# A change to a kernel

A Trainium2 kernel in raw Bass. Each change is traced through the code before it is run; then its result is given, and at the end why.

## The inputs

From the reference program:

~~~python
D_MODEL = 1024
BATCH = 1
SEQ = 256
DEPTH = 2
GRID_W = 64
CTX_LEN = 256
N_BRANCH = 4
BR_W = 512
A_HEADS = 4
A_DQK = 64
A_DV = 2 * A_DQK
A_QBLOCK = 128
ROPE_BASE = 10000.0
HY_W = BR_W
HY_ORDER = 2
HY_SHORT = 3
HY_BANDS = 16
HY_EMB = 1 + 2 * HY_BANDS
HY_HID = 64
HY_MIN_DECAY = math.log(1e-2) / 1.5
HY_MAX_DECAY = math.log(1e-2) / 0.3
FN_W = BR_W
FN_GROUPS = 4
DN_HEADS = 4
DN_DK = 128
DN_DV = 128
DN_SHORT = 3
DN_CHUNK = 64
D_FF = 4 * D_MODEL
EPS = 1e-6
OFF_AQ = 0
OFF_AK = OFF_AQ + A_HEADS * 2 * A_DQK
OFF_AV = OFF_AK + A_HEADS * 2 * A_DQK
OFF_HY = OFF_AV + A_HEADS * A_DV
OFF_FN = OFF_HY + (HY_ORDER + 1) * HY_W
OFF_DN = OFF_FN + FN_W
OFF_DZ = OFF_DN + DN_HEADS * (2 * DN_DK + DN_DV)
OFF_DA = OFF_DZ + DN_HEADS * DN_DV
OFF_DB = OFF_DA + 2 * DN_HEADS
N_IN = OFF_DB + 2 * DN_HEADS
kernel_name = 'hybrid_diffattn_hyena_fnet_gdn_dit'
F32 = jnp.float32
~~~

The reference program's inputs, by name, type and shape:

~~~text
x: float32 [1, 256, 1024]
c: float32 [1, 1024]
ctx: float32 [1, 256, 1024]
c_ctx: float32 [1024]
w_ada: float32 [2, 1024, 6144]
b_ada: float32 [2, 6144]
norm1: float32 [2, 1024]
norm2: float32 [2, 1024]
w_in: float32 [2, 1024, 5648]
attn_qk_gain: float32 [2, 2, 64]
attn_lambda: float32 [2, 4, 64]
attn_subln: float32 [2, 128]
hy_conv: float32 [2, 3, 1536]
hy_w1: float32 [2, 33, 64]
hy_b1: float32 [2, 64]
hy_freq: float32 [2, 2, 64]
hy_w2: float32 [2, 64, 64]
hy_b2: float32 [2, 64]
hy_w3: float32 [2, 64, 2048]
hy_bias: float32 [2, 2, 512]
dn_conv: float32 [2, 3, 1536]
dn_a_log: float32 [2, 2, 4]
dn_dt_bias: float32 [2, 2, 4]
dn_norm: float32 [2, 128]
w_gate: float32 [2, 4, 1024, 1024]
w_branch: float32 [2, 4, 512, 1024]
w_o: float32 [2, 1024, 1024]
w_mlp1: float32 [2, 1024, 4096]
w_mlp2: float32 [2, 4096, 1024]
~~~

## The kernel

This version passes the check below. Parts that the changes do not touch are left out, as marked.

~~~python
import math
from contextlib import ExitStack
import numpy as np
import concourse.bass as bass
from concourse import mybir
F32 = mybir.dt.float32
F32R = mybir.dt.float32r
ALU = mybir.AluOpType
ACT = mybir.ActivationFunctionType
AX = mybir.AxisListType.X
P = 128
D = 1024
KD = D // P
L = 256
T = 2 * L
# ... lines 16 to 20 left out
N_BRANCH = 4
# ... lines 22 to 25 left out
STRIP = 256
KS = 4
RAW = 4
RING = 2
UNITS = 4
WORK = 4
MODS = 48
ATT, HY, FN, DN = range(N_BRANCH)
TABLE = {}
def constant_table():
    parts = []
# ... lines 37 to 96 left out
def build(nc, x, c, ctx, c_ctx, w_ada, b_ada, norm1, norm2, w_in, attn_qk_gain, attn_lambda, attn_subln,
# ... lines 98 to 100 left out
    with es:
# ... lines 102 to 106 left out
        xT = sb("xT", [P, KD, T])
# ... lines 108 to 114 left out
        rstd = sb("rstd", [P, T])
        rows_of[1] = rstd[:, 0:2 * P].rearrange("p (a c) -> p a c", a=2)
        tmp = sb("tmp", [P, 2, T])
# ... lines 118 to 162 left out
        ident, ones = const("ident"), const("ones")
        gates_T = rstd[0:16, :]
        eps, one = const("eps"), const("one")
        psum = es.enter_context(nc.psum_tensor("psum", [P, 8, 512], F32))
        unit_bank = [psum[:, b, :] for b in range(UNITS)]
        work_bank = [psum[:, UNITS + b, :] for b in range(WORK)]
# ... lines 169 to 179 left out
        HN = [carve((KD, T), at=8192), y[:, ATT:HY + 1].rearrange("p n h t -> p (n h) t")]
# ... lines 181 to 196 left out
        t64 = tmp[:].rearrange("p a t -> p (a t)").rearrange("p (g b c) -> p g b c", g=16, b=2)
# ... lines 198 to 235 left out
        vm_banks = []
# ... lines 237 to 241 left out
        O_STAT, QK_STAT, LAM, MAXC, SUMC, HYC = 416, 448, 560, 580, 600, 620
# ... lines 243 to 256 left out
        def its_before(li, e):
            return 8 * li + (e if li < DEPTH - 1 else e - 4)
        def vm_row_chunk(ph, i):
# ... lines 260 to 265 stand in the diff
                return "hn_dve", (0 if n == 0 else 4 + 5 * (n - 1)) + (k // 2 + 1 if n == 0 or k == 0 else
                                                                       2 if k == 1 else k // 2 + 2)
            return "hn_pool", (0 if n == 0 else 4 + 3 * (n - 1)) + (k // 2 + 1 if n == 0 else k // 2)
        def dn_toks(li, blk):
            return toks(li) if blk < 4 else slice(0, T)
# ... lines 271 to 313 left out
        filled = sem("filled")
        work_free = [sem(f"work_free{b}") for b in range(WORK)]
        act_step, dve_step, pool_step = sem("act_step"), sem("dve_step"), sem("pool_step")
# ... lines 317 to 329 stand in the diff
        dnames = "vb_ready kdec_ready r_ready S_ready vn_copied o_added".split()
        SD = {n: [sem(f"{n}{d}") for d in range(2)] for n in dnames}
        counts = {}
# ... lines 333 to 337 left out
        def signals(eng, ins, s):
            k = (str(eng.engine), s.name)
            counts[k] = counts.get(k, 0) + 1
            ins.then_inc(s, 1)
# ... lines 342 to 344 left out
        first_strip, first_unit, first_mark = {}, {}, {}
# ... lines 346 to 369 left out
        def streams(li):
            return range(2) if li < DEPTH - 1 else range(1, 2)
# ... lines 372 to 431 left out
        def add_mods(li, groups, units=1):
# ... lines 433 to 437 left out
        for li in range(DEPTH):
# ... lines 439 to 458 left out
        for at, n in enumerate(load_order):
# ... lines 460 to 476 left out
        fill_at = {}
        @block.tensor
        def _(pe):
            n_fill = [0]
            n_unit = [0]
            n_strip = [0]
            def fill(key):
                n = n_fill[0]
                n_fill[0] += 1
                fill_at[key] = n
                if n >= WORK:
                    pe.wait_ge(work_free[n % WORK], n // WORK)
                return work_bank[n % WORK]
# ... lines 490 to 506 left out
            def mm(o_, a, b, start=True, stop=True):
                return nc.tensor.matmul(o_, a, b, start=start, stop=stop)
            def mm3(o_, a, b, first, last, shared=False):
                for i, (p_, q_) in enumerate(((0, 0), (1, 0), (0, 1))):
                    m = nc.tensor.matmul(o_, a(p_), b(q_), start=first and i == 0, stop=last and i == 2,
                                         skip_group_check=shared)
                return m
# ... lines 514 to 518 left out
            def feature_strips(key, li, act, after=None, between=None, part_ready=None):
                assert first_strip[key, li] == n_strip[0] and first_unit[key, li] == n_unit[0]
                n_blocks = {"dn": 12, "wo": 8}[key]
                for s_ in range(n_blocks // 2):
                    banks = [unit(), unit()]
                    tk = toks(li) if key != "dn" else dn_toks(li, BLK[2 * s_])
                    for kh in range(2):
# ... lines 526 to 531 left out
                        for cb in range(2):
                            m = block_products(banks[cb], w, cb, act(tk), KS * kh, kh, 2, tk)
                            if kh or cb:
                                m.then_inc(unit_done, 1)
                            if kh and after:
                                after(2 * s_ + cb)
                            if between:
# ... lines 539 to 548 stand in the diff
                s_, kh, cb = i // 4, i // 2 % 2, i % 2
                if kh == 0 and cb == 0:
                    fn_banks[:] = [unit(), unit()]
                if cb == 0:
                    fn_w[0] = strip()
                m = block_products(fn_banks[cb], fn_w[0], cb, h_part(toks(li)), KS * kh, kh, 2, toks(li))
# ... lines 555 to 561 stand in the diff
            def token_strip(key, li, j):
                tl = token_tiles(li, key)
                assert tok_strip[key, li, j] == n_strip[0]
# ... lines 565 to 568 left out
                for i, m_ in enumerate(tl):
# ... lines 570 to 602 left out
            def filter_angles(i):
                if i == 0:
                    pe.wait_ge(hyf_loaded, FILTER_SMALL)
                    b = fill(("f1",))
                    mm(b[:, 0:L], f_w1[0:HY_EMB, :], f_feats[0:HY_EMB, :]).then_inc(filled, 1)
                else:
                    pe.wait_ge(S["hyf_sin"], 1)
                    b = fill(("f2",))
                    mm(b[:, 0:L], f_w2, f_s).then_inc(filled, 1)
            def filter_taps(li, n):
                half = slice(HY_HID * li, HY_HID * (li + 1))
                if li + n == 0:
                    pe.wait_ge(S["hyf_sin"], 2)
# ... lines 616 to 621 left out
            def filter_scale(li, n):
                pe.wait_ge(S["hyf_taps"], 2 * li + n + 1)
# ... lines 624 to 668 left out
                        filter_nyquist(0, 0)
                mod_turn(0, FIRST_MODS - 1)
                filter_scale(0, 1)
            def norm(li, which):
                tk = toks(li) if which else slice(0, T)
# ... lines 674 to 685 stand in the diff
                    b = fill(("gates", li))
                    for k in range(KD):
                        m = mm3(b[0:16, :], lambda p_: wab_hl[:, p_, k, :], lambda q_: hhl[:, q_, k, :],
                                k == 0, k == KD - 1)
# ... lines 690 to 697 left out
                def sum_of_squares(p_):
                    pe.wait_ge(S["block_sq"], li * 4 + p_ - 3)
                    b = fill(("ss", li, p_))
                    mm(b[:, dn_toks(li, BLK[p_])], ones, sq_slot(li, p_)).then_inc(filled, 1)
# ... lines 702 to 840 left out
                def turned_products():
                    pe.wait_ge(S["y64_ready"], li + 1)
# ... lines 843 to 851 left out
                def plain_products():
                    b = fill(("V64", li))
                    for st in range(4):
                        for h in range(HEADS):
                            i = HEADS * st + h
                            for d in range(2):
                                _, hi, lo = pairs(d)[d]
                                hs, ls = slice(B * hi, B * hi + B), slice(B * lo, B * lo + B)
                                m = mm(b[hs, B * i:B * i + B], y64[ls, i, :], t_of(d, st, h)[ls, :])
                    m.then_inc(filled, 1)
                def halves(nm, a, r):
                    for half in range(2):
                        b = fill((nm, li, half))
                        for i in range(8):
                            for d in range(2):
                                g = 8 * half + i
                                m = mm(b[64 * d:64 * d + 64, 64 * i:64 * i + 64], a(d, g), r(d, g))
# ... lines 869 to 883 stand in the diff
                    halves("M128", lambda d, g: t64[near[d], g, :, :].rearrange("p b c -> p (b c)"),
                           lambda d, g: y128[near[d], g, :])
                def state_read(st):
                    for nm, a in (("KS", k_of), ("qS", q_of)):
                        for d in range(2):
                            m_ = MT[d][st]
                            if nm == "KS":
                                pe.wait_ge(SD["S_ready"][d], 3 * li + st)
                            if nm == "KS" or reads_out(li, m_):
                                b = fill((nm, li, st, d))
                                heads(b, a(m_), head_of(dS[:, d, :]))
                def new_values(st):
                    for d in range(2):
                        if st:
                            pe.wait_ge(SD["r_ready"][d], 3 * li + st)
                        else:
                            pe.wait_ge(SD["vb_ready"][d], 4 * li + 1)
                            pe.wait_ge(S["u_act" if d else "u_dve"], 2 * li + 2)
# ... lines 902 to 946 left out
            def att(li):
# ... lines 948 to 951 left out
                for i, m_ in enumerate(tiles(li)):
                    pe.wait_ge(S["o_normed"], onum(li, DN, i))
# ... lines 954 to 974 left out
                def scores(u):
                    m_, h = units[u]
                    nk = keys_of(m_)
                    for cc in range(2):
                        b = fill(("s", li, m_, h, cc))
                        sl = slice(64 * cc, 64 * cc + 64)
# ... lines 981 to 1063 left out
            def hyena(li):
# ... lines 1065 to 1069 left out
                ss = list(streams(li))
# ... lines 1071 to 1098 left out
                for i, m_ in enumerate(tiles(li)):
                    pe.wait_ge(S["z_ready"], hyz(li, 1, m_ // 2) + 1)
                    b = fill(("yh", li, m_))
                    turn(b, [HYB["u2"][:, m_, h * P:(h + 1) * P] for h in range(HEADS)]).then_inc(filled, 1)
            def fn_channels(li):
                pe.wait_ge(fnw_loaded, 16 * (li + 1))
                pe.wait_ge(S["fn_u"], 4 * (li + 1))
# ... lines 1106 to 1112 left out
            def fnet(li, gs):
                for s in streams(li):
                    for g in gs:
                        pe.wait_ge(S["fn_v"], fnn(li, s, g) + 1)
# ... lines 1117 to 1128 left out
            def merge(li):
# ... lines 1130 to 1134 left out
                with pe.Fori(0, N_BRANCH) as n:
                    for i in range(12):
# ... lines 1137 to 1147 left out
                        else:
                            if i == 4:
                                pe.wait_ge(S["ysplit"], N_BRANCH * li + 1 + n)
                            for cb in range(2):
                                g = 2 * (j - 4) + cb
                                pe.wait_ge(unit_free[g], (u0 + 8 * jj) // UNITS + 1 + n * 4)
                                block_products(unit_bank[g], w, cb, lambda q_, k: y_hl[:, q_, k, tk], 0, 0, 1, tk)\
                                    .then_inc(unit_done, 1)
# ... lines 1156 to 1162 stand in the diff
                    assert s0 == n_strip[0] and u0 == n_unit[0]
                    n_strip[0] += 16
                    n_unit[0] += 16
                    if li == 0 and hf == 0:
                        vm_banks[:] = [work_bank[(n_fill[0] + a) % WORK] for a in (1, 2)]
                    with pe.Fori(0, 4) as i:
                        for e in range(2):
                            for cb in range(2):
                                pe.wait_ge(unit_free[2 * e + cb], u0 // UNITS + i)
                            for kh in range(2):
                                if li == 0 and e and kh:
# ... lines 1174 to 1211 left out
            def vm_turn(n, i):
                pe.wait_ge(S["vm_copied"], n + 1 + i)
                pe.wait_ge(S["vm_cols"], n + 1 + i)
                nc.tensor.transpose(vm_banks[1][:, 0:P], vm_row, ident).then_inc(S["vm_turned"], 1)
            def leave():
                for i in range(4):
# ... lines 1218 to 1220 left out
                    turn(b, [xT[:, 4 * half + k, m_ * P:(m_ + 1) * P] for k in range(4)]).then_inc(filled, 1)
# ... lines 1222 to 1234 left out
        def filled_bank(eng, key):
            n = fill_at[key]
            eng.wait_ge(filled, n + 1)
            return work_bank[n % WORK]
        def give_fill(eng, key):
            eng.sem_inc(work_free[fill_at[key] % WORK], 1)
# ... lines 1241 to 1257 left out
        def split_lo(eng, n, i=0, step=0):
            r = split_no[n] % RING
            for h in range(2):
                ks = slice(KS // 2 * h, KS // 2 * (h + 1))
                eng.wait_ge(S["hi_ready"], 2 * split_no[n] + h + 1 + i * (2 * step))
                ins = eng.tensor_tensor(whl[:, r, 1, ks], raw_of(n)[:, ks], whl[:, r, 0, ks].bitcast(F32),
# ... lines 1264 to 1266 left out
        def hi_ahead(act, n):
            if split_no[n] + RING < len(split_strips):
                split_hi(act, split_strips[split_no[n] + RING], done=strip_end[n])
        def lo_ahead(eng, n):
            if split_no[n] + RING < len(split_strips):
                split_lo(eng, split_strips[split_no[n] + RING])
# ... lines 1273 to 1290 left out
        def square(eng, cb, li, hf, e, i):
# ... lines 1292 to 1294 left out
            hi, lo = (a_hl[:, o_, bass.ds(i * 4 + g, 1), tk].rearrange("p a t -> p (a t)") for o_ in range(2))
# ... lines 1296 to 1310 left out
        def scale_and_turn(eng, step, li, which, tl, scratch, ready):
            for m_ in tl:
# ... lines 1313 to 1320 left out
                else:
# ... lines 1322 to 1327 left out
                    for dst, a, b in ((q4[0], xa, ca), (q4[1], xb, sb), (q4[2], xb, cb), (q4[3], xa, sa)):
                        ins = eng.tensor_tensor(dst, a, b, ALU.mult)
                    step(ins)
                    eng.tensor_tensor(xa, q4[0], q4[1], ALU.subtract)
                    ins = eng.tensor_tensor(xb, q4[2], q4[3], ALU.add)
# ... lines 1333 to 1441 left out
        def _(act):
            def step(ins, s_=act_step):
                link(act, ins, s_)
            def f(o_, i_, fn, **kw):
                return nc.scalar.activation(o_, i_, fn, **kw)
            def copy(o_, i_):
                return nc.scalar.copy(o_, i_)
            def log_exp_tables():
                nc.scalar.preload_act_table_set("natural_log_exp_and_others")
            def rsqrt(o_, i_, n, s_, done=None, after=None):
                step(f(o_, i_, ACT.Ln, bias=eps[0:o_.shape[0]], scale=1.0 / n))
                if after:
                    after()
                step(f(o_, o_, ACT.Exp, scale=-0.5), s_)
            def load_filter():
# ... lines 1457 to 1463 left out
                act.wait_ge(S["hyf_clear"], 1)
# ... lines 1465 to 1472 left out
            def filter_sine(i):
                act.wait_ge(S["hyf_arg"], i + 1)
                step(f(f_s, f_arg, ACT.Sin), S["hyf_sin"])
            def filter_taps(li, n):
                act.wait_ge(S["hyf_sums"], 2 * li + n + 1)
# ... lines 1478 to 1501 left out
            def mod_row(li, g):
                n = first_strip[("mod", g), li]
                if in_work_bank(li, g):
                    act.wait_ge(filled, fill_at["mg", li, g] + 1)
                else:
                    act.wait_ge(unit_done, strip_end[n + 1])
                if g and in_work_bank(li, g - 1):
                    act.wait_ge(filled, fill_at["mod", li, g - 1] + 1)
                elif g:
                    act.wait_ge(S["mod_turned"], turned_in_unit(li, g - 1))
                if in_work_bank(li, g):
                    step(copy(modrow, work_bank[fill_at["mg", li, g] % WORK][:, 0:STRIP]), S["modrow_ready"])
                    give_fill(act, ("mg", li, g))
                else:
                    u = first_unit[("mod", g), li]
                    step(copy(modrow, unit_bank[u % UNITS][:, 0:STRIP]), S["modrow_ready"])
            def norm(li, which):
                tk = toks(li) if which else slice(0, T)
                n = 2 * li + which
                hn = HN[n > 0]
# ... lines 1522 to 1541 stand in the diff
                    ins.then_inc(S["hhi_ready"], 1)
                if li and which == 0:
                    act.wait_ge(S["vm_turned"], 16)
                    src = vm_banks[1][:, 0:P].rearrange("p (q m) -> p q m", q=4)[:, :, 0]
                    copy(mod[:, 1, 44:48, 1], src).then_inc(S["vm_cols"], 1)
# ... lines 1547 to 1549 left out
            def dn(li):
# ... lines 1551 to 1557 left out
                def root(p_):
                    b = filled_bank(act, ("ss", li, p_))
                    rsqrt(sq_slot(li, p_), b[:, dn_toks(li, BLK[p_])], 1, S["block_rstd"],
                          after=lambda: give_fill(act, ("ss", li, p_)))
# ... lines 1562 to 1612 left out
                def u_diagonal():
                    act.wait_ge(S["u_cleared"], li + 1)
                    act.wait_ge(S["solved"], 2 * li + 1)
                    for q in range(4):
                        qs = slice(B * q, B * q + B)
                        signals(act, f(dnU_g[qs, 16:32, qs], inv_n[qs, 16:32, :], ACT.Identity, scale=-1.0),
                                S["udiag_act"])
                def t_diagonal():
                    act.wait_ge(S["solved"], 2 * li + 2)
                    for d, half in enumerate((slice(0, 64), slice(64, 128))):
# ... lines 1623 to 1629 stand in the diff
                        d, hi, lo = pairs(a)[1]
                        ls = slice(B * lo, B * lo + B)
                        signals(act, f(dnU_g[ls, 16:32, B * hi:B * hi + B], b[ls], ACT.Identity, scale=-1.0),
# ... lines 1633 to 1640 stand in the diff
                    give_fill(act, ("Y128", li, 1))
                def u_128():
                    for half in range(2):
                        b = filled_bank(act, ("M128", li, half)).rearrange("p (g c) -> p g c", g=8)
                        signals(act, f(dnU_g[64:128, 16 + 8 * half:24 + 8 * half, 0:64], b[64:128], ACT.Identity,
                                       scale=-1.0), S["u_act"])
# ... lines 1647 to 1668 left out
                        step(copy(qk_tile(li, 1, u), b), S["token_copied"])
# ... lines 1670 to 1847 left out
            def stat_root(li, i, v, n):
                if i is not None:
                    act.wait_ge(S["stat_ready"], stat_at(li, i))
                rsqrt(v, v, n, S["stat_root"])
            def turned(li, nm, br, gain=None):
                for m_ in tiles(li):
                    b = filled_bank(act, (nm, li, m_))
                    dst = y[:, br, :, m_ * P:(m_ + 1) * P]
# ... lines 1856 to 1862 stand in the diff
                    act.dma_start(xT[:, 0:4, 0:L], hy_table[:, 1024:2048].rearrange("p (k c) -> p k c", k=4))\
                       .then_inc(hyt_loaded, 16)
                else:
                    act.dma_start(hy_tab[:, 0:1024], hy_table[:, 1024:2048]).then_inc(hyt_loaded, 16)
                if li == 0:
                    token_units("ak", li, a_qk[:, 1], ACT.Copy,
                                half_way=lambda: stat_root(li, "q", sm(QK_STAT, 32), 64))
                    lambda_exps()
                    stat_root(li, "k", sm(QK_STAT + 32, 32), 64)
# ... lines 1872 to 1892 left out
                def filters_loaded():
                    act.wait_ge(spectra_kept, 16 * DEPTH)
                    act.wait_ge(filled, fill_at["qkT", li, 1, HEADS - 1] + 1)
# ... lines 1896 to 1911 left out
                def o_scaled(m_):
                    b = filled_bank(act, ("o", li, m_))
                    act.wait_ge(S["inverse_ready"], (0 if li == 0 else NT - 2) + m_ + 1)
                    for h in range(HEADS):
                        ins = f(a_o[:, m_, h * P:(h + 1) * P], b[:, h * P:(h + 1) * P], ACT.Identity,
                                scale=exp_inverse(m_, h))
# ... lines 1918 to 1924 left out
                for u, (m_, h) in enumerate(units):
# ... lines 1926 to 1931 left out
                    for cc in range(2):
                        act.wait_ge(S["max_ready"], 2 * n + cc + 1)
                        b = filled_bank(act, ("s", li, m_, h, cc))
                        par = 2 * (n % 2) + cc
                        step(f(a_P[:, h % 2, cc, 0:nk * P], b[:, 0:nk * P], ACT.Exp, scale=q_scale(m_, h, cc),
                               bias=small[:, MAXC + 8 + par:MAXC + 9 + par],
# ... lines 1938 to 1964 left out
            def fn_copy(li, g):
                tk = toks(li)
                b = unit_bank_of(act, "fn", li, g)
                if g == 0:
                    act.wait_ge(S["zf_ready"], 2 * (hyz(li, 0, 1) + 1))
                step(copy(fn_u_[:, g, tk], b[:, tk]), S["fn_u"])
                give_unit(act, "fn", li, g)
            def hyena(li):
                act.dma_start(HYB["K1"].rearrange("p a b -> p (a b)"), spectra[li, :, 5 * BR_W:10 * BR_W])\
                   .then_inc(hyw1_loaded, 16)
                n0 = first_strip["fn", li]
                ss = list(streams(li))
# ... lines 1977 to 1991 left out
                act.wait_ge(filled, fill_at["ya", li, NT - 1] + 1)
# ... lines 1993 to 2017 left out
                turned(li, "yh", HY)
            def fnet(li, gs):
# ... lines 2020 to 2026 stand in the diff
                enter(act, ph(li, 1))
                s0, u0, m0 = strip_loop("merge", li)
                ends = [strip_end[s0 + i] - m0 for i in range(12)]
                nc.scalar.preload_act_table(ACT.Sigmoid)
                def acc_his(blocks):
                    for i in blocks:
                        act.wait_ge(S["acc_added"], 34 * li + 2 + 8 * (N_BRANCH - 1) + i + 1)
                        copy(acc_hl[:, 0, i, tk], m_acc[:, i, tk]).then_inc(S["acc_hi"], 1)
# ... lines 2035 to 2055 left out
            def vm_copy(n, i):
                act.wait_ge(S["vm_summed"], n + 2 + i)
                copy(vm_row, vm_banks[0][:, 0:P]).then_inc(S["vm_copied"], 1)
            def vm_columns(ph, i):
# ... lines 2060 to 2062 left out
                copy(mod[:, 1, bass.ds(i * 4 + 4 * c0, 4), s_], src).then_inc(S["vm_cols"], 1)
            def mlp(li):
                tk = toks(li)
                for hf in range(2):
                    s0, u0, m0 = strip_loop(("mlp1", hf), li)
                    r0 = 16 * (2 * li + hf)
                    with act.Fori(0, 4) as i:
                        for e in range(2):
# ... lines 2071 to 2074 left out
                            for cb in range(2):
                                g = 2 * e + cb
                                act.wait_ge(mlp_ready[cb], r0 // 2 + e + 1 + i * 2)
                                f(tmp[:, cb, tk], unit_bank[g][:, tk], ACT.Relu).then_inc(S["relu_ready"], 1)
# ... lines 2079 to 2099 left out
            def wo(li):
# ... lines 2101 to 2125 left out
        def _(dve):
            V = nc.vector
            def step(ins, s_=dve_step):
                link(dve, ins, s_)
# ... lines 2130 to 2220 left out
            def mod_cols(li, g):
# ... lines 2222 to 2226 left out
                parts = b[:, 0:STRIP].rearrange("p (f k s) -> p f s k", f=2, k=4)[:, :, 0:2, :]
# ... lines 2228 to 2234 left out
            def amps(li, w):
                ss = slice(1, 2) if li and w else slice(0, 2)
# ... lines 2237 to 2242 left out
            def vm_sums(ph, i, step_, j):
                s_, _ = vm_row_chunk(ph, 0)
                dve.wait_ge(vm_loaded[j], 64 * ph + 16 + i * (16 * step_))
                for k2 in range(2):
# ... lines 2247 to 2250 left out
                    else:
# ... lines 2252 to 2254 left out
                        ins = V.scalar_tensor_tensor(vm_acc if k == 7 else vm_part, w, c_, vm_part, MUL, ADD)
                    ins.then_inc(S["vm_step"], 1)
            def norm(li, which):
# ... lines 2258 to 2265 stand in the diff
                        dve.wait_ge(S[nm], count)
                        dve.wait_ge(S["hhi_ready"], KD * nn + k + 1)
                        for s_ in ss:
                            sl = slice(s_ * L, (s_ + 1) * L)
                            ins = V.scalar_tensor_tensor(hhl[:, 1, k, sl], hn[:, k, sl],
# ... lines 2271 to 2276 stand in the diff
                        ins = V.tensor_tensor(hn[:, k, tk], hn[:, k, tk], rstd[:, tk], MUL)
                    for s_ in ss if nn == 0 else ():
                        sl = slice(s_ * L, (s_ + 1) * L)
# ... lines 2280 to 2292 stand in the diff
                low(2, 3)
                scaled(6)
                low(4, 5, 6, 7)
                dve.wait_ge(S["h_ready"], KD * (nn + 1))
                if nn == 0:
# ... lines 2298 to 2330 left out
            def dn(li):
# ... lines 2332 to 2378 left out
                def key_matrix(m_):
                    b = filled_bank(dve, ("kk", li, m_))
                    for d in range(2):
# ... lines 2382 to 2384 left out
                        for h in range(HEADS):
                            hs = slice(h * P, (h + 1) * P)
                            ins = V.scalar_tensor_tensor(dnA[:, u, hs], b[:, hs], col(BR2, m_, d, h), dnI[:, u, hs],
# ... lines 2388 to 2416 left out
                def y_64():
                    b = filled_bank(dve, ("Y64", li)).rearrange("p (g c) -> p g c", g=16)
                    cp(y64, b, S["y64_ready"])
                    give_fill(dve, ("Y64", li))
                def u_64():
                    b = filled_bank(dve, ("M64", li)).rearrange("p (g c) -> p g c", g=16)
                    for a in range(2):
# ... lines 2424 to 2436 stand in the diff
                    cp(y128[:, 0:8, :], b, S["y128_dve"])
                    give_fill(dve, ("Y128", li, 0))
                def u_128():
                    for half in range(2):
                        b = filled_bank(dve, ("M128", li, half)).rearrange("p (g c) -> p g c", g=8)
                        ts(dnU_g[0:64, 8 * half:8 * half + 8, 64:128], b[0:64], -1.0, None, MUL, s_=S["u_dve"])
                        dve.wait_ge(S["u_act"], 2 * li + half + 1)
# ... lines 2444 to 2452 left out
                def residues(st):
                    for d in range(2):
# ... lines 2455 to 2457 left out
                        for h in range(HEADS):
                            hs = slice(h * P, (h + 1) * P)
                            v = dP1[:, d, hs]
                            ins = V.scalar_tensor_tensor(v, b[:, hs], col(BEG, m_, d, h), v, MUL, ADD)
                        step(ins, SD["r_ready"][d])
                        give_fill(dve, ("KS", li, st, d))
                def read_states(st):
                    for d in range(2):
# ... lines 2466 to 2469 left out
                        if st % 2:
                            for h in range(HEADS):
                                hs = slice(h * P, (h + 1) * P)
                                v = o_dn[:, m_, hs]
                                ins = V.scalar_tensor_tensor(v, b[:, hs], col(EGC, m_, d, h), v, MUL, ADD)
# ... lines 2475 to 2478 left out
                def states(st):
                    for d in range(2):
# ... lines 2481 to 2484 left out
                        else:
                            for h in range(HEADS):
                                hs = slice(h * P, (h + 1) * P)
                                v = dS[:, d, hs]
                                ins = V.scalar_tensor_tensor(v, v, col(ETOT, m_, d, h), b[:, hs], MUL, ADD)
# ... lines 2490 to 2731 left out
            def hyena(li):
                dve.wait_ge(S["hy_u"], 12 * (li + 1))
                ss = streams(li)
# ... lines 2735 to 2756 left out
            def merge(li):
# ... lines 2758 to 2761 left out
                def acc_los(blocks):
                    for k in blocks:
                        dve.wait_ge(S["acc_hi"], KD * li + k + 1)
# ... lines 2765 to 2791 left out
            def residual(key, li, gate):
                n0, per = first_strip[key, li], (2 if key == "wo" else 4)
                for blk in range(KD):
# ... lines 2795 to 2800 left out
                    if key == "wo":
# ... lines 2802 to 2805 left out
                    for s_ in streams(li):
                        sl = slice(s_ * L, (s_ + 1) * L)
                        ins = V.scalar_tensor_tensor(xT[:, blk, sl], b[:, sl], mod[:, li, gate + blk, s_:s_ + 1],
# ... lines 2809 to 2815 stand in the diff
                    s0, u0, m0 = strip_loop(("mlp1", hf), li)
                    r0 = 16 * (2 * li + hf)
                    if hf:
                        dve.wait_ge(unit_done, strip_end[first_strip[("mlp2", 0), li] + 15])
# ... lines 2820 to 2848 left out
        def _(pool):
            G = nc.gpsimd
            def step(ins, s_=pool_step):
                link(pool, ins, s_)
            def norm(li, which):
                n = 2 * li + which
                hn = HN[n > 0]
# ... lines 2856 to 2862 left out
                def scaled(k, done):
                    for s_ in (range(2) if which == 0 else streams(li)):
                        sl = slice(s_ * L, (s_ + 1) * L)
                        ins = G.tensor_scalar(hn[:, k, sl], xT[:, k, sl], amp[:, li, which, k, s_:s_ + 1], None,
                                              ALU.mult)
                    signals(pool, ins, done)
                if n:
# ... lines 2870 to 2875 left out
                    pool.wait_ge(S["xa_ready"], KD * n)
                else:
# ... lines 2878 to 2881 left out
                    pool.wait_ge(S["x_ready"], KD)
# ... lines 2883 to 2885 left out
                pool.wait_ge(S["rstd_ready"], n + 1)
                if n:
                    nm, count = hn_ready(n, 1)
                    pool.wait_ge(S[nm], count)
                if n:
                    pool.wait_ge(S["h_ready"], KD * n + 1)
                for k in range(3 if n else 1, KD, 2):
                    G.tensor_tensor(hn[:, k, tk], hn[:, k, tk], rstd[:, tk], ALU.mult).then_inc(S["hn_pool"], 1)
                pool.wait_ge(S["h_ready"], KD * (n + 1))
# ... lines 2895 to 2903 left out
            def ahead(key, li):
                n0 = first_strip[key, li]
# ... lines 2906 to 2965 left out
            def turn_tables():
                for which in range(2):
                    gain = qkgain[:, 64 * which:64 * which + 64].rearrange("p (a h f) -> p a h f", a=2, h=2)
                    for i in range(4):
                        half = gain[:, :, i % 3 > 0, :].unsqueeze(1).to_broadcast([P, 2, 2, 16])
                        ins = G.tensor_tensor(turns[:, which, i], ropes[i % 2], half, ALU.mult)
                step(ins, S["turns_ready"])
            def add_bias(n):
                for i in (0, 1, 4):
                    ins = G.tensor_tensor(spectrum(n, i), spectrum(n, i), HYB["bias"][:, n, :], ALU.add)
# ... lines 2976 to 3060 left out
~~~

## The check

Each version is built for the chip and then run in the instruction-level simulator with its race detector on. The run must end, and the outputs must be finite and agree with the reference within bounds. A version can fail by a data race, a semaphore race, a deadlock, NaN or inf, wrong values, a read of memory that it has not written, or a refusal by the build. The simulator fills memory that was never written with NaN and refuses most reads of bytes that still belong to an earlier tile.

## Change 1, to the kernel above

~~~diff
--- before.py
+++ after.py
@@ -260,6 +260,10 @@
             return (0, i) if ph == 0 else (1, 4 * (ph - 1) + i)
         def pairs(a):
             return [(0, 2 * a + 1, 2 * a), (1, 2 * a, 2 * a + 1)]
+        def squares_of(n):
+            return 2 * (n - 1)
+        def last_of_norm(n):
+            return first_strip["wo", n // 2] + 7 if n % 2 else first_strip[("mlp2", 1), n // 2 - 1] + 15
         def hn_ready(n, k):
             on_dve = k % 2 == 0 or (n and k == 1)
             if on_dve:
@@ -317,13 +321,13 @@
         act_left, dve_left, pool_left = sem("act_left"), sem("dve_left"), sem("pool_left")
         names = ("cols_ready cT_ready rstd_ready h_ready x_ready x_added gate_cols "
                  "g_ready decays_ready block_conv block_silu block_sq block_rstd block_normed block_tok "
-                 "token_copied o_normed y_turned stat_ready stat_root q_ready k_ready qkT_ready max_ready "
-                 "exp_ready a_ready aT_ready turns_ready odd_ready eo_ready anti_ready hyk_ready hyf_clear hyf_arg hyf_sin hyf_cut hyf_sums hyf_taps z_ready zf_ready hy_u fn_u fn_v "
+                 "token_copied o_normed stat_ready stat_root q_ready k_ready qkT_ready max_ready "
+                 "exp_ready a_ready aT_ready norm_part sq_last turns_ready odd_ready eo_ready anti_ready hyk_ready hyf_clear hyf_arg hyf_sin hyf_cut hyf_sums hyf_taps z_ready zf_ready hy_u fn_u fn_v "
                  "sg_ready mul_done acc_added relu_ready out_ready out_ready_dve out_stored hi_ready lo_ready modrow_ready "
                  "hn_dve hn_pool hhi_ready hyf_done yhi_ready ysplit acc_split wab_split sq_summed last_sq acc_hi xa_ready "
                  "gates_turned fn_odd mod_turned amp_ready inverse_ready "
                  "vm_step vm_summed vm_copied vm_turned vm_cols g_split k_sums kr_ready scales_ready far_ready decay_ready A_ready dit_ready it_ready diag_copied solved u_cleared udiag_dve "
-                 "udiag_act tdiag y64_ready m64_dve m64_act t64_dve t64_act y128_dve y128_act u_dve u_act").split()
+                 "udiag_act y64_ready m64_dve m64_act t64_dve y128_dve y128_act u_dve u_act").split()
         S = {n: sem(n) for n in names}
         mlp_ready = [sem(f"mlp_ready{i}") for i in range(2)]
         square_step = [sem(f"square_step{i}") for i in range(2)]
@@ -539,10 +543,15 @@
                                 between(4 * s_ + 2 * kh + cb)
             def both_blocks(banks, w, act, kh, tk, part_ready):
                 for k in range(KS):
-                    part_ready(KS * kh + k)
+                    part_ready(KS * kh + k, 0)
                     for cb in range(2):
-                        m = mm3(banks[cb][:, tk], lambda p_: w[:, p_, k, cb * P:(cb + 1) * P],
-                                lambda q_: act(tk)(q_, KS * kh + k), kh + k == 0, kh == 1 and k == KS - 1)
+                        for p_ in range(2):
+                            mm(banks[cb][:, tk], w[:, p_, k, cb * P:(cb + 1) * P], act(tk)(0, KS * kh + k),
+                               kh + k + p_ == 0, False)
+                    part_ready(KS * kh + k, 1)
+                    for cb in range(2):
+                        m = mm(banks[cb][:, tk], w[:, 0, k, cb * P:(cb + 1) * P], act(tk)(1, KS * kh + k),
+                               False, kh == 1 and k == KS - 1)
                         if k == KS - 1 and (kh or cb):
                             m.then_inc(unit_done, 1)
             def fn_piece(li, i):
@@ -555,7 +564,7 @@
                 if kh or cb:
                     m.then_inc(unit_done, 1)
             def h_part_ready(li, which):
-                return lambda k: pe.wait_ge(S["h_ready"], KD * (2 * li + which) + k + 1)
+                return lambda k, lo: pe.wait_ge(S["h_ready" if lo else "hhi_ready"], KD * (2 * li + which) + k + 1)
             def h_part(tk):
                 return lambda q_, k: hhl[:, q_, k, tk]
             token_banks = []
@@ -674,12 +683,21 @@
                 n = 2 * li + which
                 b = fill(("ms", li, which))
                 pe.wait_ge(S["sq_summed"], n + 1)
-                mm(b[:, tk], ones, tmp[:, 1, tk], True, False)
-                if n:
-                    pe.wait_ge(S["last_sq"], 2 * n)
-                    mm(b[:, tk], ones, rstd[:, tk], False, False)
-                pe.wait_ge(S["last_sq"], 2 * n + 1)
-                mm(b[:, tk], ones, tmp[:, 0, tk], False, True).then_inc(filled, 1)
+                at = squares_of(n)
+                if n == 0:
+                    mm(b, ones, tmp[:, 1, :], True, False)
+                    pe.wait_ge(S["last_sq"], 1)
+                    mm(b, ones, tmp[:, 0, :], False, True).then_inc(filled, 1)
+                    return
+                pe.wait_ge(S["last_sq"], n + 1)
+                parts = [slice(s_ * L, (s_ + 1) * L) for s_ in (range(2) if which == 0 else streams(li))]
+                for sl in parts:
+                    for i, v in enumerate((tmp[:, 1, sl], rstd[:, sl])):
+                        nc.tensor.matmul(b[:, sl], ones, v, start=i == 0, stop=False, skip_group_check=True)
+                for i, sl in enumerate(parts):
+                    pe.wait_ge(S["sq_last"], at + 1 + i)
+                    m = nc.tensor.matmul(b[:, sl], ones, tmp[:, 0, sl], start=False, stop=True, skip_group_check=True)
+                    m.then_inc(S["norm_part"] if i < len(parts) - 1 else filled, 1)
             def dn(li):
                 def gates():
                     pe.wait_ge(S["wab_split"], li + 1)
@@ -869,15 +887,15 @@
                         m.then_inc(filled, 1)
                 def y_halves():
                     pe.wait_ge(S["udiag_dve"], 4 * li + 4)
-                    pe.wait_ge(S["udiag_act"], 4 * li + 4)
+                    pe.wait_ge(S["udiag_act"], 8 * li + 4)
                     pe.wait_ge(S["m64_dve"], 2 * li + 2)
-                    pe.wait_ge(S["m64_act"], 2 * li + 2)
+                    pe.wait_ge(S["m64_act"], 3 * li + 2)
                     far, near = (slice(64, 128), slice(0, 64)), (slice(0, 64), slice(64, 128))
                     halves("Y128", lambda d, g: dnA_g[far[d], 16 * d + g, near[d]],
                            lambda d, g: dnU_g[far[d], 16 * d + g, far[d]])
                 def turned_halves():
                     pe.wait_ge(S["t64_dve"], li + 1)
-                    pe.wait_ge(S["t64_act"], li + 1)
+                    pe.wait_ge(S["m64_act"], 3 * li + 3)
                     pe.wait_ge(S["y128_dve"], li + 1)
                     pe.wait_ge(S["y128_act"], li + 1)
                     near = (slice(0, 64), slice(64, 128))
@@ -1156,7 +1174,7 @@
             def tail(li):
                 tk = toks(li)
                 feature_strips("wo", li, lambda tk: lambda q_, k: acc_hl[:, q_, k, tk],
-                               part_ready=lambda k: pe.wait_ge(S["acc_split"], KD * li + k + 1))
+                               part_ready=lambda k, lo: pe.wait_ge(S["acc_split" if lo else "acc_hi"], KD * li + k + 1))
                 norm(li, 1)
                 for hf in range(2):
                     s0, u0, m0 = strip_loop(("mlp1", hf), li)
@@ -1522,20 +1540,39 @@
                 if n:
                     act.wait_ge(S["x_added"], 24 * li + 8 * which - 1)
                     f(rstd[:, tk], xT[:, KD - 2, tk], ACT.Square).then_inc(S["last_sq"], 1)
+                else:
+                    act.wait_ge(S["sq_summed"], n + 1)
                     act.wait_ge(S["x_added"], 24 * li + 8 * which)
-                act.wait_ge(S["sq_summed"], n + 1)
-                f(tmp[:, 0, tk], xT[:, KD - 1, tk], ACT.Square).then_inc(S["last_sq"], 1)
+                    f(tmp[:, 0, tk], xT[:, KD - 1, tk], ACT.Square).then_inc(S["last_sq"], 1)
                 if which:
-                    hi_ahead(act, first_strip["wo", li] + 7)
+                    hi_ahead(act, last_of_norm(n))
                 elif li:
                     s0, u0, m0 = strip_loop(("mlp2", 1), li - 1)
                     split_hi(act, s0 + 3 + RING, 3, 4, m0 + 8 + 3 * 8)
-                b = filled_bank(act, ("ms", li, which))
-                rsqrt(rstd[:, tk], b[:, tk], D, S["rstd_ready"], after=lambda: give_fill(act, ("ms", li, which)))
+                if n == 0:
+                    b = filled_bank(act, ("ms", li, which))
+                    rsqrt(rstd[:, tk], b[:, tk], D, S["rstd_ready"], after=lambda: give_fill(act, ("ms", li, which)))
+                ss = range(2) if which == 0 else streams(li)
+                parts = [slice(s_ * L, (s_ + 1) * L) for s_ in ss]
+                if n:
+                    for i, sl in enumerate(parts):
+                        if i < len(parts) - 1:
+                            act.wait_ge(S["norm_part"], 3 * n - 2)
+                            b = work_bank[fill_at["ms", li, which] % WORK]
+                        else:
+                            b = filled_bank(act, ("ms", li, which))
+                        ins = f(rstd[:, sl], b[:, sl], ACT.Ln, bias=eps, scale=1.0 / D)
+                    step(ins)
+                    give_fill(act, ("ms", li, which))
+                    for i, sl in enumerate(parts):
+                        f(rstd[:, sl], rstd[:, sl], ACT.Exp, scale=-0.5)                            .then_inc(S["norm_part" if i < len(parts) - 1 else "rstd_ready"], 1)
                 for k in range(KD):
                     nm, count = hn_ready(n, k)
-                    act.wait_ge(S[nm], count)
-                    for s_ in (range(2) if which == 0 else streams(li)):
+                    for s_ in ss:
+                        if n and k + s_ == 0 and len(ss) == 2:
+                            act.wait_ge(S["norm_part"], 3 * n)
+                        else:
+                            act.wait_ge(S[nm], count)
                         sl = slice(s_ * L, (s_ + 1) * L)
                         ins = f(hhl[:, 0, k, sl], hn[:, k, sl], ACT.Identity,
                                 bias=mod[:, li, 24 * which + k, s_:s_ + 1])
@@ -1623,7 +1660,7 @@
                         inv = (inv_n, inv_t)[d][half, 16 * d:16 * d + 16, :]
                         for b_ in range(2):
                             signals(act, f(t64[half, :, b_, :], inv, ACT.Identity, scale=nhalf[half, b_:b_ + 1]),
-                                    S["tdiag"])
+                                    S["udiag_act"])
                 def u_64():
                     b = filled_bank(act, ("M64", li)).rearrange("p (g c) -> p g c", g=16)
                     for a in range(2):
@@ -1633,8 +1670,8 @@
                                 S["m64_act"])
                 def t_64():
                     b = filled_bank(act, ("V64", li)).rearrange("p (g c) -> p g c", g=16)
-                    act.wait_ge(S["tdiag"], 4 * li + 4)
-                    signals(act, f(t64[64:96, :, 1, :], b[64:96], ACT.Identity, scale=-1.0), S["t64_act"])
+                    act.wait_ge(S["udiag_act"], 8 * li + 8)
+                    signals(act, f(t64[64:96, :, 1, :], b[64:96], ACT.Identity, scale=-1.0), S["m64_act"])
                 def y_128():
                     b = filled_bank(act, ("Y128", li, 1)).rearrange("p (g c) -> p g c", g=8)
                     step(copy(y128[:, 8:16, :], b), S["y128_act"])
@@ -1856,7 +1893,7 @@
                     if br == HY and m_ % 2:
                         dst = dst[:, :, ::-1]
                     step(f(dst, hd(b), ACT.Identity, scale=gain) if gain is not None else copy(dst, hd(b)),
-                         S["y_turned"])
+                         act_step)
                     give_fill(act, (nm, li, m_))
             def att(li):
                 if li:
@@ -2020,7 +2057,7 @@
                 for s_ in streams(li):
                     for g in gs:
                         b = filled_bank(act, ("fy", li, s_, g))
-                        step(copy(y[:, FN, g, s_ * L:(s_ + 1) * L], b[:, 0:L]), S["y_turned"])
+                        step(copy(y[:, FN, g, s_ * L:(s_ + 1) * L], b[:, 0:L]), act_step)
                         give_fill(act, ("fy", li, s_, g))
             def merge(li):
                 tk = toks(li)
@@ -2258,8 +2295,9 @@
                 nn = 2 * li + which
                 hn = HN[nn > 0]
                 tk = toks(li) if which else slice(0, T)
-                dve.wait_ge(S["rstd_ready"], nn + 1)
                 ss = range(2) if which == 0 else streams(li)
+                if nn == 0:
+                    dve.wait_ge(S["rstd_ready"], 1)
                 def low(*ks):
                     for k in ks:
                         nm, count = hn_ready(nn, k)
@@ -2271,6 +2309,20 @@
                                                          mod[:, li, 24 * which + k, s_:s_ + 1],
                                                          hhl[:, 0, k, sl].bitcast(F32), ADD, SUB)
                         signals(dve, ins, S["h_ready"])
+                def first_scaled():
+                    dve.wait_ge(S["sq_summed"], nn + 1)
+                    parts = [slice(s_ * L, (s_ + 1) * L) for s_ in ss]
+                    for sl in parts:
+                        x = xT[:, KD - 1, sl]
+                        V.tensor_tensor(tmp[:, 0, sl], x, x, MUL).then_inc(S["sq_last"], 1)
+                    for i, sl in enumerate(parts):
+                        if i < len(parts) - 1:
+                            dve.wait_ge(S["norm_part"], 3 * nn - 1)
+                        else:
+                            dve.wait_ge(S["rstd_ready"], nn + 1)
+                        dve.wait_ge(S["xa_ready"], KD * (nn - 1) + 1)
+                        ins = V.tensor_tensor(hn[:, 0, sl], hn[:, 0, sl], rstd[:, sl], MUL)
+                        ins.then_inc(S["norm_part"] if i < len(parts) - 1 else S["hn_dve"], 1)
                 def scaled(k):
                     if nn:
                         dve.wait_ge(S["xa_ready"], KD * (nn - 1) + k + 1)
@@ -2280,13 +2332,15 @@
                         ins = V.scalar_tensor_tensor(hn[:, k, sl], xT[:, k, sl],
                                                      amp[:, li, which, k, s_:s_ + 1], rstd[:, sl], MUL, MUL)
                     ins.then_inc(S["hn_dve"], 1)
-                scaled(0)
                 if nn:
+                    first_scaled()
                     scaled(1)
                     low(0)
                     scaled(2)
                     low(1)
+                    lo_ahead(dve, last_of_norm(nn))
                 else:
+                    scaled(0)
                     scaled(2)
                     low(0, 1)
                 scaled(4)
@@ -2424,13 +2478,13 @@
                         d, hi, lo = pairs(a)[0]
                         ls = slice(B * lo, B * lo + B)
                         step(V.tensor_scalar(dnU_g[ls, 0:16, B * hi:B * hi + B], b[ls], -1.0, None, MUL), S["m64_dve"])
-                    dve.wait_ge(S["m64_act"], 2 * li + 2)
+                    dve.wait_ge(S["m64_act"], 3 * li + 2)
                     give_fill(dve, ("M64", li))
                 def t_64():
                     b = filled_bank(dve, ("V64", li)).rearrange("p (g c) -> p g c", g=16)
-                    dve.wait_ge(S["tdiag"], 4 * li + 4)
+                    dve.wait_ge(S["udiag_act"], 8 * li + 8)
                     ts(t64[32:64, :, 0, :], b[32:64], -1.0, None, MUL, s_=S["t64_dve"])
-                    dve.wait_ge(S["t64_act"], li + 1)
+                    dve.wait_ge(S["m64_act"], 3 * li + 3)
                     give_fill(dve, ("V64", li))
                 def y_128():
                     b = filled_bank(dve, ("Y128", li, 0)).rearrange("p (g c) -> p g c", g=8)
@@ -2809,7 +2863,8 @@
                                                      xT[:, blk, sl], MUL, ADD)
                     step(ins, S["x_added"])
                     dve.sem_inc(unit_free[(first_unit[key, li] + blk) % UNITS], 1)
-                lo_ahead(dve, n0 + 4 * per - 1)
+                if key == ("mlp2", 0):
+                    lo_ahead(dve, n0 + 4 * per - 1)
             def mlp(li):
                 tk = toks(li)
                 for hf in range(2):
~~~

### Trace

1. The diff, hunk by hunk.
- Helpers: `squares_of(n)` = 2(n-1); `last_of_norm(n)` names a strip.
- Semaphores: `y_turned`, `tdiag`, `t64_act` removed; `norm_part`, `sq_last` added.
- `both_blocks`: products with activation part 0 first, part 1 after a second `part_ready`.
- `h_part_ready`: `hhi_ready` for part 0, `h_ready` for part 1.
- PE `norm`: for n > 0 the sum of squares is issued per stream into columns 0:256 and 256:512 of the one work bank `("ms", li, which)`; touches `last_sq`, `sq_last`, `norm_part`, `filled`.
- `y_halves`, `turned_halves`: new counts on `udiag_act`, `m64_act`.
- `tail`: `acc_hi` or `acc_split` by `lo`.
- ACT `norm`: last square moved away for n > 0; Ln and Exp per stream; waits on `norm_part`.
- ACT `t_diagonal`, `t_64`, `turned`, `fnet`: signals moved to `udiag_act`, `m64_act`, `act_step`.
- DVE `norm`: `first_scaled` squares into `tmp[:, 0]` and scales `hn[:, 0]`; `lo_ahead` moved here.
- DVE `u_64`, `t_64`: new counts.
- DVE `residual`: `lo_ahead` only for `("mlp2", 0)`.

2. Trips of `norm`. L = 256, T = 512. n = 0: early return. n = 1 (li 0, which 1): `streams(0)` = range(2), two parts. n = 2 (li 1, which 0): two parts. n = 3 (li 1, which 1): `streams(1)` = range(1, 2), one part, 256:512.

3. Counts of `last_sq` and `sq_last`. ACT increments `last_sq` once per norm: 1 at n = 0, then 2, 3, 4. PE waits for `n + 1`: 2, 3, 4. DVE increments `sq_last` once per part: 1, 2 at n = 1; 3, 4 at n = 2; 5 at n = 3. PE waits `at + 1 + i`: 1, 2; 3, 4; 5. Every wait has its increment, all from one engine.

4. Counts of `norm_part`. At n = 1: PE increments to 1 on the part-0 closing matmul; ACT waits `3n - 2` = 1. ACT's Exp of part 0 brings it to 2; DVE waits `3n - 1` = 2. DVE's product brings it to 3; ACT waits `3n` = 3. At n = 2 the values are 4, 5, 6. At n = 3 `len(parts) - 1` = 0, so nothing increments or waits. Can a foreign increment meet a wait? Each increment stands behind the wait for the one before, and PE's increment at n = 2 follows work that depends on `hhi_ready` of n = 1. The chain is unambiguous.

5. PE `norm` at n = 1 by hand, all into bank `b`, output on all 128 partitions since `ones` is the stationary operand:
- m1: `b[:, 0:256]`, `tmp[:, 1]`, start=True.
- m2: `b[:, 0:256]`, `rstd`, start=False.
- m3: `b[:, 256:512]`, `tmp[:, 1]`, start=True, since `start=i == 0` resets with each `sl`.
- m4: `b[:, 256:512]`, `rstd`, start=False.
- m5: `b[:, 0:256]`, `tmp[:, 0]`, start=False, increments `norm_part`.
- m6: `b[:, 256:512]`, `tmp[:, 0]`, start=False, increments `filled`.
Does m5 add to the partial sum of m1 and m2? The Trainium skill, "PSUM — Partial Sum Buffer", states that a first matmul clears the written-bits of the whole 2 KiB bank on the quadrants it writes, and that a later matmul without that flag overwrites where the bit is clear. `psum` is [P, 8, 512] fp32, so both halves lie in one bank. m3 clears the bits of columns 0:256, so m5 overwrites. Stream 0's sum holds only the squares of chunk KD-1, about an eighth of the total. `rstd[:, 0:256]` is finite and too large by roughly a factor of √8. `skip_group_check=True` is set on these matmuls, so the group check is switched off for them. The error repeats at n = 2; n = 3 has one group and is right. At n = 2 the wrongly normed stream feeds keys, values and states that the output stream uses. This is a certain wrong value.

6. Accesses to the same bank after m5. ACT does `act.wait_ge(S["norm_part"], 3 * n - 2)` and then `f(rstd[:, sl], b[:, sl], ACT.Ln, ...)` on `b[:, 0:256]`. That wait covers m1 to m5, as matmuls complete in program order. Is the read ordered against m6, which writes `b[:, 256:512]`? m6 waits only on `sq_last` ≥ 2, which DVE gives from `V.tensor_tensor(tmp[:, 0, sl], x, x, MUL)` without any wait on ACT. ACT waits on `filled` only for i = 1, after the first Ln is issued. No line orders the first Ln and m6 in either direction. The Trainium skill, "PSUM — Partial Sum Buffer", states that a TensorE write and a ScalarE read on one bank and quadrant collide even on disjoint columns, and that guards go by bank. Both accesses span all four quadrants. With the second DVE square finishing right behind the first, m6 is issued as m5 completes, the moment ACT is released. This is a bank conflict on every schedule as far as ordering goes, met at n = 1.

7. SBUF around `rstd`. The first Ln writes `rstd[:, 0:256]`, last read by m2, closed by `norm_part` ≥ 1. The second writes `rstd[:, 256:512]`, read by m4, closed by `filled`. `step(ins)` follows the last Ln and precedes both Exps; the body of `link` is left out. `scaled(1)` reads all of `rstd` after `first_scaled` waited on `rstd_ready` ≥ nn + 1. These hold.

8. DVE `first_scaled`. It reads `xT[:, KD - 1]`, written by DVE itself in `residual` under `step(ins, S["x_added"])`. It writes `tmp[:, 0]` after `sq_summed` ≥ nn + 1, the wait ACT used for the same write. Operands are fp32 in SBUF from partition 0, legal. `hn_dve` gets one increment for k = 0, as `scaled(0)` gave, on the last part; `hn_ready(n, 0)` stays valid. ACT's k = 0, s_ = 0 read of `hn[:, 0, 0:256]` follows `norm_part` ≥ 3n, DVE's product.

9. `both_blocks`. The start flag `kh + k + p_ == 0` is true once per bank; the stop and `unit_done` stay on the last part-1 product. The three products (0,0), (1,0), (0,1) of `mm3` are all present. `hhi_ready` ≥ KD·n + k + 1 covers `hhl[:, 0, k]`; `acc_hi` ≥ KD·li + k + 1 covers `acc_hl[:, 0, k]`, the count DVE already uses. No fault appears here.

10. Merged semaphores. `udiag_act`: 4 from `u_diagonal`, 4 from `t_diagonal`, 8 per layer; waits 8li + 4 and 8li + 8. `m64_act`: 2 from `u_64`, 1 from `t_64`; waits 3li + 2 and 3li + 3. The counts fit if ACT calls `u_diagonal` before `t_diagonal` and `u_64` before `t_64`; the waits on `solved` (2li + 1, then 2li + 2) suit that order, and the call lines are left out.

11. Moved `lo_ahead`. For wo, n0 + 4·2 - 1 = n0 + 7; for `("mlp2", 1)`, n0 + 15. `last_of_norm(1)`, `(3)` give wo + 7 and `last_of_norm(2)` gives mlp2 + 15, so the strips match. For the last layer's `("mlp2", 1)` no norm follows; whether a split strip remains there depends on omitted lines. Moving it after `low(1)` places it behind ACT's `hi_ahead`, so no cycle shows.

12. Weighing. Two faults stand at n = 1: the unordered ScalarE read against m6 in one bank (step 6), and the overwritten accumulation (step 5). The wrong values show only at the final comparison, while the bank conflict is met during the run with the race detector on. The forecast is a data race on the `"ms"` bank, with wrong values next should the conflict go unflagged.

Verdict before the run: it fails with a data race (chance of passing: 3 in 100).

### Result

The version failed with a data race.

~~~text
PsumBankConflict: PSUM bank conflict (core 0): Activation READ(psum) and the earlier PE WRITE(psum) both use PSUM bank 5, partitions 0-31, and nothing orders them: the earlier instruction is PE instruction #3649 and engine Activation is only synchronized with PE instructions through #3648.
Prior Instruction I-3604 :  PE Matmult wait:S[sq_last]>=2 out=[dt.float32@psum_set+2816:[[4096, 128], [1, 256]]] in=[dt.float32@tmp_set+256:[[1024, 128], [1, 256]], dt.float32@tab_set+128:[[900, 128], [1, 128]]] start_tensor_calc=False stop_tensor_calc=True tile_size=(128, 128) tile_position=(0, 0)  update:S[filled]++1
Current Instruction I-10486 : ACT Activation wait:S[norm_part]>=1 out=[dt.float32@rstd_set:[[512, 128], [1, 256]]] in=[dt.float32@psum_set+2560:[[4096, 128], [1, 256]], dt.float32@tab_set+898:[[900, 128], [1, 1]], 0.0009765625, 0] func=ActivationFunctionType.Ln 
~~~

## Trying a fix

Step 6 found this: I-10486 is the first Ln, released by norm_part>=1 and synchronized through PE #3648; I-3604, #3649, is m6 in the same bank 5. The repair orders m6 behind that Ln, and also cures step 5's second start flag.

~~~diff
--- before.py
+++ after.py
@@ -692,9 +692,11 @@
                 pe.wait_ge(S["last_sq"], n + 1)
                 parts = [slice(s_ * L, (s_ + 1) * L) for s_ in (range(2) if which == 0 else streams(li))]
-                for sl in parts:
+                for j, sl in enumerate(parts):
                     for i, v in enumerate((tmp[:, 1, sl], rstd[:, sl])):
-                        nc.tensor.matmul(b[:, sl], ones, v, start=i == 0, stop=False, skip_group_check=True)
+                        nc.tensor.matmul(b[:, sl], ones, v, start=i + j == 0, stop=False, skip_group_check=True)
                 for i, sl in enumerate(parts):
                     pe.wait_ge(S["sq_last"], at + 1 + i)
+                    if i:
+                        pe.wait_ge(S["norm_part"], 4 * n - 2)
                     m = nc.tensor.matmul(b[:, sl], ones, tmp[:, 0, sl], start=False, stop=True, skip_group_check=True)
                     m.then_inc(S["norm_part"] if i < len(parts) - 1 else filled, 1)
@@ -1558,9 +1560,11 @@
                     for i, sl in enumerate(parts):
                         if i < len(parts) - 1:
-                            act.wait_ge(S["norm_part"], 3 * n - 2)
+                            act.wait_ge(S["norm_part"], 4 * n - 3)
                             b = work_bank[fill_at["ms", li, which] % WORK]
                         else:
                             b = filled_bank(act, ("ms", li, which))
                         ins = f(rstd[:, sl], b[:, sl], ACT.Ln, bias=eps, scale=1.0 / D)
+                        if i < len(parts) - 1:
+                            ins.then_inc(S["norm_part"], 1)
                     step(ins)
                     give_fill(act, ("ms", li, which))
@@ -1571,5 +1575,5 @@
                     for s_ in ss:
                         if n and k + s_ == 0 and len(ss) == 2:
-                            act.wait_ge(S["norm_part"], 3 * n)
+                            act.wait_ge(S["norm_part"], 4 * n)
                         else:
                             act.wait_ge(S[nm], count)
@@ -2318,5 +2322,5 @@
                     for i, sl in enumerate(parts):
                         if i < len(parts) - 1:
-                            dve.wait_ge(S["norm_part"], 3 * nn - 1)
+                            dve.wait_ge(S["norm_part"], 4 * nn - 1)
                         else:
                             dve.wait_ge(S["rstd_ready"], nn + 1)
~~~

The Ln of stream 0 now gives norm_part 2, which m6 awaits, so the bank is never shared. Only m1 clears the bits; m3 overwrites its clear columns and m5 adds. Four increments per two-part norm form one chain: 1 to 4, then 5 to 8, without a cycle. The risks are a miscount, the merged semaphores and the moved lo_ahead, whose neighbours are partly left out and which the run had perhaps not reached. A pass is more likely than not. Chance of passing: 77 in 100.

The patched version passed the check.

The pass confirms that the four hunks together bring order and sums within the check's bounds; it was not run on a chip. It proves neither the added wait nor the single start flag alone. The patch cures both faults and keeps the per-stream Ln and Exp. It gives up any overlap of m6 with the first Ln, which one shared bank forbids; a second work bank, written in PE `norm` and read and freed in ACT `norm`, would allow it.

## Why change 1 failed

The deciding rule comes from the Trainium skill, "PSUM — Partial Sum Buffer": a TensorE write and a ScalarE read on one bank and quadrant collide even on disjoint columns. A chip would be harmed when the two overlap: error status 1004 and wrong reads.

Before the change, one accumulation group covered all of `tk`, and ACT read it through `filled_bank`, behind its closing matmul.

The trace in hindsight. Step 6 decided it and named the exact pair. One detail of step 11 is off: ACT calls `hi_ahead` only under `if which:` (n = 1 and 3), and at n = 2 it calls `split_hi` directly. The result settles the doubt in step 12 on whether the conflict would be flagged: it was, before any comparison of values. Step 5's overwrite was never shown by a run, since the patched version mends it together with the conflict; it follows from the skill page, and its "about an eighth" and √8 assume chunks of like size. Step 4's chain of three counts was sound for its waits, but held nothing that kept m6 back. Step 7 rested on the left-out body of `link`, step 10 on left-out call order, step 11 on left-out strip lists; the patched version changes none of these, and it passes.

To carry over. When a change splits one PSUM bank's output into column parts so that a reader can start early, check that each matmul still to write that bank and quadrant is either covered by the reader's wait or itself waits for the reader, as m6 does in the patch. Check also whether a second `start=True` falls inside an open group there.
